# A change to a kernel

A Trainium2 kernel in Tile. Each change is traced through the code before it is run; then its result is given, and at the end why.

## The inputs

From the reference program:

~~~python
D_MODEL = 1024
BATCH = 1
SEQ = 256
DEPTH = 1
GLA_HEADS = 4
GLA_DK = 64
GLA_DV = 128
GLA_GATE_RANK = 16
GLA_GATE_TEMP = 16.0
GLA_CHUNK = 64
SWA_HEADS = 8
SWA_KV_HEADS = 2
SWA_HEAD_DIM = 64
SWA_WINDOW = 128
SWA_BLOCK = 128
PEER_HEADS = 8
PEER_N_KEYS = 128
PEER_N_EXPERTS = PEER_N_KEYS * PEER_N_KEYS
PEER_QUERY_DIM = 256
PEER_TOPK = 16
PEER_TOKEN_BLOCK = 128
RMS_EPS = 1e-6
GLA_QK_WIDTH = GLA_HEADS * GLA_DK
GLA_WIDTH = GLA_HEADS * GLA_DV
SWA_WIDTH = SWA_HEADS * SWA_HEAD_DIM
SWA_KV_WIDTH = SWA_KV_HEADS * SWA_HEAD_DIM
MIX_WIDTH = GLA_WIDTH + SWA_WIDTH
IN_WIDTH = 2 * GLA_QK_WIDTH + GLA_WIDTH + GLA_GATE_RANK + GLA_WIDTH + SWA_WIDTH + 2 * SWA_KV_WIDTH
DEPTH_2 = 2
N_HEADS = 8
HEAD_DIM = D_MODEL // N_HEADS
Q_LORA = 256
KV_LORA = 128
IDX_HEADS = 8
IDX_DIM = 64
IDX_TOPK_MAX = 256
N_KV_GROUPS = 2
HEADS_PER_GROUP = N_HEADS // N_KV_GROUPS
CMP_LEN = 32
CMP_STRIDE = 16
CMP_HID = 256
SLC_BLK = 64
N_SLC_MAX = 16
WIN = 512
D_FF = 4 * D_MODEL
Q_BLK = 128
def setup_inputs(seed=0):
    out = dict(first_inputs(seed))
    for name, value in second_inputs(seed + 1).items():
        if name != "x":
            out[name + "_2"] = value
    return out
def setup_inputs(seed=0):
    import zlib
    import numpy as np
    out = dict(_drawn_inputs(seed))
    spreads = {}
    factors = {'norm2_g': 3.291,
     'b_gla_alpha': 2.944,
     'gla_norm_g': 3.818,
     'swa_norm_g': 3.269,
     'g_attn_2': 2.708,
     'g_mlp_2': 15.709,
     'a_g_q_lat_2': 3.11,
     'a_g_kv_lat_2': 8.0,
     'a_g_k_idx_2': 3.164,
     'g_kv_shared_2': 200.0,
     'cmp_pos_k_2': 28.37,
     'g_final_2': 175.449,
     'cmp_pos_v_2': 64.0}
    for name, (base, spread) in spreads.items():
        noise = np.random.default_rng([zlib.crc32(name.encode()), seed]).standard_normal(out[name].shape)
        drawn = base * np.exp(spread * noise) if base else spread * noise
        out[name] = __import__('jax').numpy.asarray(drawn.astype(out[name].dtype))
    for name, factor in factors.items():
        out[name] = (out[name] * factor).astype(out[name].dtype)
    return out
~~~

## The kernel

This version passes the check below. Parts that the changes do not touch are left out, as marked.

~~~python
import functools
import itertools
from contextlib import ExitStack
import numpy as np
import concourse.bass as bass
import concourse.tile as tile
from concourse import mybir
F32 = mybir.dt.float32
F32R = mybir.dt.float32r
U32 = mybir.dt.uint32
AF = mybir.ActivationFunctionType
ALU = mybir.AluOpType
# ... lines 13 to 15 left out
P = 128
T = 256
D = 1024
KC = D // P
# ... lines 20 to 36 left out
class Kernel:
    def __init__(self, ctx, tc, ins):
        self.tc, self.nc, self.ins = tc, tc.nc, ins
        self.ctx = ctx
        self.cpool = ctx.enter_context(tc.tile_pool(name="consts", bufs=1))
        self.ring = ctx.enter_context(tc.tile_pool(name="ring", bufs=1))
        self.small = ctx.enter_context(tc.tile_pool(name="small", bufs=4))
        self.psum = ctx.enter_context(tc.tile_pool(name="psum", bufs=8, space=PSUM))
# ... lines 45 to 75 left out
    def weight(self, name, *idx, last=False):
        n = self.used
        assert self.order[n][:2] == (name, idx), (self.order[n], name, idx)
        self.prefetch(1 if last else 1 + self.ahead)
        if last:
# ... lines 81 to 92 left out
    def load(self, pool, src, shape, name, dtype=F32, **kw):
        t = pool.tile(shape, dtype, name=name, **kw)
        self.nc.sync.dma_start(t, src)
        return t
    def bcast_row(self, pool, src, n, name, **kw):
        return self.load(pool, bass.AP(tensor=src.tensor, offset=src.offset, ap=[[0, P], [1, n]]), [P, n], name, **kw)
    def sumsq(self, src, out, scale=1.0):
        n = src.shape[-1]
        junk = self.small.tile([P, 512], F32, name="sq_junk", tag="sq_junk", bufs=1)
        self.nc.scalar.activation(junk[:, :n], src, AF.Square, scale=scale, accum_out=out)
# ... lines 103 to 106 left out
    def rstd(self, ssq, n, cols):
        v = self.small.tile([P, 4], F32, name="rstd_v")
        self.nc.vector.tensor_scalar(v[:, :cols], ssq, 1.0 / n, EPS, op0=ALU.mult, op1=ALU.add)
        return self.power(v[:, :cols], cols)
    def x_meansq(self, x=None, eps=EPS, tts=(0, 1)):
# ... lines 112 to 120 left out
        nc.vector.tensor_scalar(v, v, 1.0 / D, eps, op0=ALU.mult, op1=ALU.add)
# ... lines 122 to 137 left out
    def scaled_split(self, p, gain, out, k):
        nc = self.nc
        hi, lo = out
        for kk in range(2):
            c = gain[:, kk:kk + 1]
            nc.scalar.activation(hi[:, k + kk], p[:, kk], AF.Copy, scale=c)
            nc.vector.scalar_tensor_tensor(lo[:, k + kk], p[:, kk], c, hi[:, k + kk].bitcast(F32),
                                           op0=ALU.mult, op1=ALU.subtract)
    def modulated_T(self, pool, steps, gs, shift, out, natural):
        nc = self.nc
        hi, lo = out
        xr = pool.tile([P, 2, D], F32, name="x_normed")
        ps = []
        def meansq(tt):
            ms = self.x_meansq(tts=(tt,))
            return self.power(ms, 1)
        def norm(tt, r):
            if tt == 0:
                nc.vector.tensor_scalar(xr[:, tt], self.x[:, tt], r, None, op0=ALU.mult)
            else:
                nc.vector.tensor_scalar(xr[:, tt, :512], self.x[:, tt, :512], r, None, op0=ALU.mult)
                nc.scalar.activation(xr[:, tt, 512:], self.x[:, tt, 512:], AF.Copy, scale=r)
            for k in range(KC):
                if tt == 0 and k % 2 == 0:
                    ps.append(self.ps().rearrange("p (k t) -> p k t", k=2))
                nc.tensor.transpose(ps[k // 2][:, k % 2, tt * P:(tt + 1) * P], xr[:, tt, k * P:(k + 1) * P], self.ident)
        low = []
        for tt, h in steps:
            if (tt, h) == (1, 0):
                r = meansq(0)
                self.prefetch(1, low)
            elif (tt, h) == (1, 1):
                norm(0, r)
        norm(1, meansq(1))
        low.pop()()
        full = {}
        for k in range(0, KC + 2, 2):
            if k < KC:
                f = full[k] = pool.tile([P, 2, T], F32, name="h_full", tag="h_full", bufs=4)
                p, g, s = ps[k // 2], gs[:, k:k + 2], shift[:, k:k + 2]
                nc.scalar.activation(f[:, 0], p[:, 0], AF.Identity, scale=g[:, 0:1], bias=s[:, 0:1])
                nc.vector.tensor_scalar(f[:, 1], p[:, 1], g[:, 1:2], s[:, 1:2], op0=ALU.mult, op1=ALU.add)
            if k:
                self.split(full[k - 2], hi[:, k - 2:k], lo[:, k - 2:k])
        def back():
            for tt, h in itertools.product(range(2), range(2)):
                p = self.ps()
                for k in range(4):
                    f = full[4 * h + k - k % 2][:, k % 2]
                    nc.tensor.transpose(p[:, k * P:(k + 1) * P], f[:, tt * P:(tt + 1) * P], self.ident)
                (nc.vector.tensor_copy if h else nc.scalar.copy)(natural[:, tt, h * 512:(h + 1) * 512], p)
        return back
# ... lines 190 to 202 left out
    def stationary_steps(self, name, tiles, hT, evac):
        tiles = [j if isinstance(j, tuple) else (j,) for j in tiles]
        for j0 in range(0, len(tiles), 2):
            js = tiles[j0:j0 + 2]
            p = self.ps().rearrange("p (j t) -> p j t", j=2)
            for i, j in enumerate(js):
                hi, lo = self.weight(name, *j)
                for k in range(KC):
                    s = slice(k * P, (k + 1) * P)
                    self.mm3(p[:, i], (hi[:, s], lo[:, s]), (hT[0][:, k], hT[1][:, k]), k == 0, k == KC - 1)
# ... lines 213 to 216 left out
    def stationary(self, name, tiles, hT, evac, fill=lambda: None):
        for _ in self.stationary_steps(name, tiles, hT, evac):
            fill()
    def moving_steps(self, name, chunks, hT, evac, calm=None):
        p = [[self.ps() for _ in range(2)] for _ in range(2)]
        for n, c in enumerate(chunks):
            idx = c if isinstance(c, tuple) else (c,)
            w = self.weight(name, *idx, last=n >= len(chunks) - (calm or self.calm))
            last = self.moving_step(p, (hT[0][:, idx[-1]], hT[1][:, idx[-1]]), n, len(chunks), w)
            if n < len(chunks) - 1:
                yield
            for tt, h in last:
                evac(tt, h, p[tt][h])
                yield tt, h
    def moving(self, name, chunks, hT, evac):
        for _ in self.moving_steps(name, chunks, hT, evac):
            pass
    def moving_step(self, p, x, k, n, w):
# ... lines 235 to 239 left out
        def products(tt, h, kk, a, b):
            x, w = parts[kk]
            self.nc.tensor.matmul(p[tt][h], x[a][:, tt * P:(tt + 1) * P], w[b][:, h * 512:(h + 1) * 512],
                                  start=(kk == 0 and a == 0 and b == 0), stop=(kk == n - 1 and a == 1))
        if k < n - 1:
            for tt, (a, b), h in itertools.product(range(2), passes, range(2)):
                products(tt, h, k, a, b)
            return ()
        def banks():
            for tt, h in itertools.product(range(2), range(2)):
                for kk, (a, b) in itertools.product((k - 1, k), passes):
                    products(tt, h, kk, a, b)
                yield tt, h
        return banks()
    def add_to_x(self, tt, h, p, scale=None):
        s = slice(h * 512, (h + 1) * 512)
        if scale is None:
            self.nc.vector.tensor_add(self.x[:, tt, s], self.x[:, tt, s], p)
        else:
            self.nc.vector.scalar_tensor_tensor(self.x[:, tt, s], p, scale[:, tt:tt + 1], self.x[:, tt, s],
                                                op0=ALU.mult, op1=ALU.add)
    def col_to_row(self, col, n):
        p = self.ps()
        for k in range(n // P):
            self.nc.tensor.transpose(p[:, k * P:(k + 1) * P], col[:, k:k + 1].to_broadcast([P, P]), self.ident)
        return p[:, :n]
    def gated_add(self, pool, out, x, p, gate):
        t = pool.tile([P, 512], F32, name="gated", tag="gated", bufs=2)
        self.nc.vector.tensor_mul(t, p, gate)
        self.nc.vector.tensor_add(out, x, t)
    def ada_dot(self, pool, j, bufs):
        nc = self.nc
        w = pool.tile([P, D], F32, name="w_ada", tag="w_ada", bufs=bufs)
        nc.sync.dma_start(w, self.ins["w_ada"][j])
# ... lines 274 to 279 stand in the diff
                for i in range(2):
# ... lines 281 to 293 stand in the diff
        nc.sync.dma_start(self.ident, ins["c_ident"])
        for tt in range(2):
            nc.sync.dma_start(self.x[:, tt], ins["x"][tt])
        nc.sync.dma_start(b_ada, ins["b_ada"])
        nc.sync.dma_start(g12, ins["norm_g"])
        nc.sync.dma_start(self.wal, ins["w_gla_alpha"])
        bal = ins["b_gla_alpha"]
        nc.sync.dma_start(self.bal, bass.AP(tensor=bal.tensor, offset=bal.offset, ap=[[0, P], [1, T]]))
        b1 = tmp.tile([P, KC], F32, name="b_scale")
        nc.vector.tensor_scalar(b1, b_ada[:, KC:2 * KC], 1.0, None, op0=ALU.add)
        r = self.power(self.x_meansq(), 2)
        diag = tmp.tile([P, 2, P], F32, name="diag_r")
        for tt in range(2):
            nc.vector.tensor_scalar(diag[:, tt], self.ident, r[:, tt:tt + 1], None, op0=ALU.mult)
        out = [self.ps().rearrange("p (j t) -> p j t", j=2) for _ in range(4)]
        px = [self.ps().rearrange("p (k t) -> p k t", k=2) for _ in range(KC // 2)]
        def columns(k):
            self.ada_dot(tmp, KC + k, 8)
            self.ada_dot(tmp, k, 8)
            gs, shift = self.mod[:, KC + k:KC + k + 1], self.mod[:, k:k + 1]
            nc.vector.scalar_tensor_tensor(gs, gs, b1[:, k:k + 1], g12[:, 0, k:k + 1], op0=ALU.add, op1=ALU.mult)
            nc.vector.tensor_add(shift, shift, b_ada[:, k:k + 1])
            for tt in range(2):
                nc.tensor.matmul(px[k // 2][:, k % 2, tt * P:(tt + 1) * P], self.x[:, tt, k * P:(k + 1) * P], diag[:, tt],
                                 start=True, stop=True)
        full = [tmp.tile([P, 2, T], F32, name=f"h_full{i}") for i in range(KC // 2)]
        def products(k):
            f = full[k // 2][:, k % 2]
            nc.scalar.activation(f, px[k // 2][:, k % 2], AF.Identity, scale=self.mod[:, KC + k:KC + k + 1],
                                 bias=self.mod[:, k:k + 1])
            w = self.whole_weight("w_in_a", k)
            for j in range(8):
                nc.tensor.matmul(out[j // 2][:, j % 2], w[:, j * P:(j + 1) * P], f, start=(k == 0 and j % 2 == 0),
                                 stop=(k == KC - 1 and j % 2 == 1))
            if k % 2:
                self.split(full[k // 2], hT[0][:, k - 1:k + 1], hT[1][:, k - 1:k + 1])
        columns(0)
        for k in range(KC):
            if k < KC - 1:
                columns(k + 1)
            products(k)
        self.prefetch(2)
        return out
    def mod_col(self, s):
        return self.mod[:, s * KC:(s + 1) * KC]
    def scale_gain(self, s, gain):
        m = self.mod_col(s)
        self.nc.vector.scalar_tensor_tensor(m, m, 1.0, gain, op0=ALU.add, op1=ALU.mult)
        return m
    def gate_row(self, pool, s, name):
        row = pool.tile([P, D], F32, name=name)
        for h in range(2):
# ... lines 346 to 355 stand in the diff
            nc.scalar.activation(self.cact, self.cact, AF.Silu)
            self.mod = self.cpool.tile([P, 48], F32, name="mod")
            self.b_ada = self.cpool.tile([P, 48], F32, name="b_ada")
            hT = self.pair(hpool, "hT")
            g12 = pool.tile([P, 2, KC], F32, name="norm_g")
            self.wal = pool.tile([16, T], F32, name="wal")
            self.bal = pool.tile([P, T], F32, name="bal")
            with tc.tile_pool(name="mod_h", bufs=1, side="right", reuse_waits="tile") as tmp:
                first = self.first_products(tmp, g12, hT)
            qT = pool.tile([P, 2, T], F32, name="gq")
            kT = pool.tile([P, 2, T], F32, name="gk")
            sqT = pool.tile([P, 4, T], F32, name="sq")
            skT = pool.tile([P, T], F32, name="sk")
            svT = pool.tile([P, T], F32, name="svT")
            alr = pool.tile([16, T], F32, name="alr")
            v = pool.tile([P, 2, 512], F32, name="gv")
            r = pool.tile([P, 2, 512], F32, name="gr")
            y = pool.tile([P, 2, D], F32, name="ycat")
            def evac(js, p):
                for i, j in enumerate(js):
                    q = p[:, i]
                    if j == 0:
                        nc.vector.tensor_copy(alr, q[:16])
                    elif j < 3:
                        nc.scalar.activation(qT[:, j - 1], q, AF.Copy, scale=0.125)
                    elif j < 5:
                        nc.vector.tensor_copy(kT[:, j - 3], q)
                    elif j == 5:
                        nc.scalar.copy(skT, q)
                    elif j == 6:
                        nc.scalar.copy(svT, q)
                    else:
                        nc.scalar.activation(sqT[:, j - 7], q, AF.Copy, scale=0.125)
            def evac_m(tt, h, p):
                if h == 0:
                    nc.vector.tensor_copy(v[:, tt], p)
                else:
# ... lines 393 to 430 stand in the diff
            with tc.manual_schedule(engines={mybir.EngineType.DVE, mybir.EngineType.Activation}):
                for n in range(7):
# ... lines 433 to 446 stand in the diff
    def gla_log_decay(self, gp, alr, dot):
        nc = self.nc
        wal, bal = self.wal, self.bal
        a = gp.tile([P, 2, T], F32, name="log_a", bufs=1)
        z = gp.tile([P, 2, T], F32, name="z", bufs=1)
        e = gp.tile([P, 2, T], F32, name="ez", bufs=1)
        p = self.ps().rearrange("p (t c) -> p t c", t=2)
        for tt in range(2):
            nc.tensor.matmul(p[:, tt], alr[:, tt * P:(tt + 1) * P], wal, start=True, stop=True)
        with self.tc.manual_schedule(engines={mybir.EngineType.DVE}):
            nc.vector.tensor_add(z, p, bal[:, None, :].to_broadcast([P, 2, T]))
            nc.vector.scalar_tensor_tensor(e, z, -1.0, z, op0=ALU.mult, op1=ALU.min)
            for k in range(2):
                dot(k)
            nc.scalar.activation(e, e, AF.Exp)
            nc.scalar.activation(e, e, AF.Ln, bias=1.0)
            nc.vector.scalar_tensor_tensor(a, z, 0.0, e, op0=ALU.min, op1=ALU.subtract)
            parts = tuple(gp.tile([P, 2, T], F32R, name=f"log_a_{s}", bufs=1) for s in ("hi", "lo"))
            return parts, self.split(a, *parts)
    def gla_scores(self, gp, a, qT, kT, fill):
        nc, ins = self.nc, self.ins
        seg = gp.tile([P, 9, P], F32R, name="seg_r", bufs=1)
        nc.scalar.copy(seg, self.load(gp, ins["c_seg"], [P, 9, P], "seg", bufs=1))
        mask = self.load(gp, ins["c_gmask"], [P, 8, P], "gmask", bufs=1)
        S = [gp.tile([P, 2, 2, P], F32, name=f"gS{h}", bufs=1) for h in range(2)]
        S01 = [gp.tile([P, 2, P], F32, name=f"gSx{h}", bufs=1) for h in range(2)]
        for h in range(2):
            nc.gpsimd.memset(S[h], 0.0)
        def scores(h, ks, qs, pairs):
            ps = self.ps().rearrange("p (c i t) -> p c i t", c=2, i=2)
            rr = slice(h * 64, h * 64 + 64)
            for n, (c, c2) in enumerate(pairs):
                for i in range(2):
# ... lines 480 to 488 left out
        def decays(lv):
# ... lines 490 to 496 left out
            ex = gp.tile([P, 2, 2, T], F32, name="gex", bufs=1)
# ... lines 498 to 500 left out
        def decayed(lv):
# ... lines 502 to 504 left out
            Y = gp.tile([P, 2, T], F32, name="gY")
# ... lines 506 to 523 left out
    def gla_out(self, gp, S, S01, v, r, y):
        nc, ins = self.nc, self.ins
        gn = self.bcast_row(gp, ins["gla_norm_g"], 512, "gla_g", bufs=1)
        for tt in range(2):
            nc.vector.tensor_mul(r[:, tt], r[:, tt], gn)
        for tt in range(2):
# ... lines 530 to 539 left out
            for h in range(4):
                s = slice(h * P, (h + 1) * P)
                nc.vector.scalar_tensor_tensor(y[:, tt, s], po[:, h], rs[:, h:h + 1], r[:, tt, s],
                                               op0=ALU.mult, op1=ALU.mult)
    def swa_steps(self, sp, sqT, skT, svT, y):
        nc, ins = self.nc, self.ins
        dist = self.load(sp, ins["c_swa"], [P, T], "swa_dist")
# ... lines 547 to 549 left out
        for h in range(8):
            nc.scalar.activation(alibi[:, h], dist, AF.Copy, scale=2.0 ** -(h + 1))
# ... lines 552 to 557 left out
        def scores(b):
# ... lines 559 to 573 left out
            nc.vector.tensor_scalar(nm, mx, -1.0, None, op0=ALU.mult)
# ... lines 575 to 578 left out
            for h in range(8):
                nc.scalar.activation(sc[:, h], sc[:, h], AF.Exp, bias=nm[:, h:h + 1], accum_out=den[:, h:h + 1])
# ... lines 581 to 590 left out
        def values(b):
# ... lines 592 to 598 left out
            nc.vector.tensor_tensor(out=o, in0=po, in1=dens[b][:, :, None].to_broadcast([P, 8, 64]), op=ALU.mult)
# ... lines 600 to 603 left out
            nc.vector.scalar_tensor_tensor(y[:, b, 512:], of, rs[:, 0:1], gn, op0=ALU.mult, op1=ALU.mult)
# ... lines 605 to 607 left out
    def experts(self, pool, gpool, hT, h_nat):
        nc, ins, tc = self.nc, self.ins, self.tc
# ... lines 610 to 617 left out
        def outputs(tt, first, last, uvs, w):
            if first:
                po[tt] = [self.ps() for _ in range(2)]
            for i, uv in enumerate(uvs):
                d = pool.tile([P, P], F32, name="diag_w", tag="diag_w", bufs=4)
                nc.scalar.activation(d, self.ident, AF.Copy, scale=w[:, i:i + 1])
                for h in range(2):
                    nc.tensor.matmul(po[tt][h], d, uv[:, D + h * 512:D + (h + 1) * 512], start=first and i == 0,
                                     stop=last and i == len(uvs) - 1)
        with tc.manual_schedule(engines={mybir.EngineType.DVE, mybir.EngineType.Activation, mybir.EngineType.Pool}):
            queries, route = self.route(pool, hT)
            groups = [(tt, h) for tt in range(2) for h in range(8)]
            routes = {0: route(*groups[0])}
            late = self.late_modulation(junk)
            halves = []
            for k in range(KC // 2):
                t = pool.tile([P, 2 * D], F32, name="uv", tag="uv", bufs=EXPERT_TILES)
                for i in range(2):
                    nc.sync.dma_start(t[:, i * D:(i + 1) * D], ins["w_ada"][5 * KC + 2 * k + i])
# ... lines 637 to 639 left out
            for w in halves[:2]:
                next(late)(w)
# ... lines 642 to 649 left out
            for w in halves[2:]:
                next(late)(w)
            for n in range(len(groups)):
# ... lines 653 to 658 left out
                w = pool.tile([P, SLOTS], F32, name="expert_w", bufs=3)
                mine = uvs.pop(n)
                starts = [0, 4, 8, 10, 12, 14, 15] if n == len(groups) - 1 else [0, 4, 8, 12]
                batches = [slice(i, j) for i, j in zip(starts, starts[1:] + [SLOTS])]
                weighed = 0
                def weigh(c):
                    nc.vector.tensor_tensor(out=w[:, c], in0=act[:, c], in1=state["gate"][:, c], op=ALU.mult)
                    outputs(tt, n % 8 == 0 and c.start == 0, n % 8 == 7 and c.stop == SLOTS, mine[c], w[:, c])
                for s in range(SLOTS):
                    if n == 0:
                        next(queries, None)
                    if more:
                        next(routes[n + 1][1], None)
                        if s >= 4:
                            next(routes[n + 1][1], None)
                    nc.vector.scalar_tensor_tensor(junk, mine[s][:, :D], 1.0, h_nat[:, tt], op0=ALU.mult, op1=ALU.mult,
                                                   accum_out=a[:, s:s + 1])
                    c = next((c for c in batches if c.stop == s + 1), None)
                    if c is not None:
                        nc.scalar.activation(act[:, c], a[:, c], AF.Gelu)
                    c = batches[weighed]
                    if c.stop + min(2, c.stop - c.start) == s + 1:
                        weigh(c)
                        weighed += 1
                    if s == (0 if n == 0 else ROUTED) and more:
                        for _ in routes[n + 1][1]:
                            pass
                        uvs[n + 1] = [gather(routes[n + 1][0]["idx"], s) for s in range(SLOTS)]
                for c in batches[weighed:]:
                    weigh(c)
            m = self.mod_col(5)
            nc.vector.tensor_add(m, m, self.b_ada[:, 5 * KC:])
            gate2 = self.gate_row(gpool, 5, "gate2")
# ... lines 692 to 698 stand in the diff
        def top16(src, vals, idx):
            nc.vector.max(out=vals[:, :8], in_=src)
            yield
            nc.vector.max_index(out=idx[:, :8], in_max=vals[:, :8], in_values=src)
            nc.vector.match_replace(out=src, in_to_replace=vals[:, :8], in_values=src, imm_value=-3e38)
            yield
            nc.vector.max(out=vals[:, 8:], in_=src)
            nc.vector.max_index(out=idx[:, 8:], in_max=vals[:, 8:], in_values=src)
            yield
        waiting = []
        def queries(js, p):
            q = rp.tile([P, 2, T], F32, name="pq", bufs=2)
            nc.scalar.copy(q, p)
            waiting.append((js, q))
        def scores(js, q):
            for i, n in enumerate(js):
                ps = self.ps().rearrange("p (t n) -> p t n", t=4)
                for tt in range(2):
                    nc.tensor.matmul(ps[:, tt], q[:, i, tt * P:(tt + 1) * P], keys[:, n % 2], start=True, stop=True)
                nc.scalar.copy(s_all[:, :, n], ps[:, :2])
        def head_steps():
            for n, _ in enumerate(self.stationary_steps("w_peer_q", range(16), hT, queries)):
                if waiting and (n == 1 or n % 2 == 0):
                    scores(*waiting.pop())
                yield
            scores(*waiting.pop())
            yield
        def group(tt, h):
            state = {}
            def steps():
                new = lambda name, shape, dt=F32: rp.tile([P] + shape, dt, name=name, bufs=3)
                top, topi = new("top_v", [2, 16]), new("top_i", [2, 16], U32)
                for side in range(2):
                    yield from top16(s_all[:, tt, 2 * h + side], top[:, side], topi[:, side])
                cand = new("cand", [16, 16])
                nc.vector.tensor_tensor(out=cand, in0=top[:, 0, :, None].to_broadcast([P, 16, 16]),
                                        in1=top[:, 1, None, :].to_broadcast([P, 16, 16]), op=ALU.add)
                yield
                best, besti = new("best_v", [16]), new("best_i", [16], U32)
                yield from top16(cand.rearrange("p a b -> p (a b)"), best, besti)
                neg, den, gate = new("gate_neg", [1]), new("gate_den", [1]), new("gate", [16])
                nc.vector.tensor_scalar(neg, best[:, :1], -1.0, None, op0=ALU.mult)
                nc.scalar.activation(gate, best, AF.Exp, bias=neg, accum_out=den)
                rank, rankf, topf = new("rank", [2, 16], U32), new("rank_f", [2, 16]), new("top_f", [2, 16])
                nc.vector.tensor_scalar(rank[:, 0], besti, 4, None, op0=ALU.logical_shift_right)
                nc.vector.tensor_scalar(rank[:, 1], besti, 15, None, op0=ALU.bitwise_and)
                nc.vector.tensor_copy(rankf, rank)
                nc.vector.tensor_copy(topf, topi)
                yield
                oh = rp.tile([P, 2, 16, 16], F32, name="lookup", bufs=2)
                bc = lambda t: t.to_broadcast([P, 2, 16, 16])
                nc.vector.tensor_tensor(out=oh, in0=bc(rankf[:, :, :, None]), in1=bc(iota[:, None, None, :]),
                                        op=ALU.is_equal)
                yield
                nc.vector.tensor_tensor(out=oh, in0=oh, in1=bc(topf[:, :, None, :]), op=ALU.mult)
                yield
                key, idx = new("key", [2, 16]), new("idx", [16], U32)
                nc.vector.tensor_reduce(key, oh, axis=AX.X, op=ALU.add)
                nc.vector.scalar_tensor_tensor(idx, key[:, 0], float(P), key[:, 1], op0=ALU.mult, op1=ALU.add)
                yield
                nc.vector.reciprocal(den, den)
                nc.vector.tensor_scalar(gate, gate, den, None, op0=ALU.mult)
                state.update(idx=idx, gate=gate)
                yield
            return state, steps()
        return head_steps(), group
    def run(self, out):
        nc, ins, tc = self.nc, self.ins, self.tc
        pool = lambda name, **kw: tc.tile_pool(name=name, bufs=1, reuse_waits="tile", **kw)
        with ExitStack() as late:
# ... lines 769 to 777 stand in the diff
            x_old = [self.x[:, tt, h * 512:(h + 1) * 512] for tt in range(2) for h in range(2)]
            xpool = self.ctx.enter_context(pool("x2"))
            self.x = xpool.tile([P, 2, D], F32, name="x_res")
            self.gains = self.load(xpool, ins["gains"], [P, 4, KC], "gains")
            self.distance_bias(xpool)
        self.latent_attention(xpool, (x_old, po, gate2), late)
        self.ahead, self.calm = 5, 2
        self.mlp(xpool, 0, 0)
        self.sparse_attention(xpool)
        self.mlp(xpool, 1, 3, out)
    def bias_rows(self, pool, dpool):
        nc, ins = self.nc, self.ins
        self.bias_dram = dpool.tile([8, P, 384], F32, name="bias_dram")
        rb = pool.tile([33, 8], F32, name="rel_bias")
        nc.gpsimd.memset(rb[32:33], NEG)
        nc.sync.dma_start(rb[:32], ins["rel_bias"])
        oh = self.load(pool, ins["c_bucket"], [33, 384], "bucket")
        rep = pool.tile([33, 8, 16], F32, name="rel_bias16")
        nc.vector.tensor_copy(rep, rb[:, :, None].to_broadcast([33, 8, 16]))
        p = self.ps()
        nc.tensor.matmul(p[:, :384], rep.rearrange("p h r -> p (h r)"), oh, start=True, stop=True)
        row = pool.tile([P, 384], F32, name="bias_row")
        nc.scalar.copy(row, p[:, :384])
        nc.sync.dma_start(self.bias_dram.rearrange("h (r c) j -> (h r) c j", c=8),
                          row[:, None, :].to_broadcast([P, 8, 384]))
    def distance_bias(self, pool):
        self.bias = pool.tile([P, 8, T], F32, name="bias")
        d = self.bias_dram
        self.nc.sync.dma_start(self.bias, bass.AP(tensor=d.tensor, offset=d.offset + P - 1,
                                                  ap=[[383, P], [P * 384, 8], [1, T]]))
    def softmax_rows(self, L, mx, weight=None, floor=None):
        nc = self.nc
        n = L.shape[1]
        if floor is None:
            nc.vector.tensor_scalar(mx, mx, -1.0, None, op0=ALU.mult)
        else:
            nc.vector.tensor_scalar(mx, mx, floor, -1.0, op0=ALU.max, op1=ALU.mult)
        den = self.small.tile([P, 4], F32, name="sm_den", bufs=8)[:, :n]
        for i in range(n):
            nc.scalar.activation(L[:, i], L[:, i], AF.Exp, bias=mx[:, i:i + 1], accum_out=den[:, i:i + 1])
# ... lines 818 to 822 left out
        for i in range(n):
            last = nc.vector.tensor_scalar(L[:, i], L[:, i], den[:, i:i + 1], None, op0=ALU.mult)
        return last
    def add_max(self, out, in0, in1, mx):
        self.nc.vector.tensor_tensor_reduce(out=out, in0=in0, in1=in1, scale=1.0, scalar=-3e38, op0=ALU.add, op1=ALU.max,
                                            accum_out=mx)
# ... lines 829 to 841 left out
    def latents(self, pool, pr, g, eps, rx, lat, latT, widx, absorbed):
# ... lines 843 to 855 left out
        def squares(parts):
            ms = self.small.tile([P, len(parts), 2], F32, name="lat_ms", bufs=2)
            for i, (s0, n) in enumerate(parts):
                self.sumsq(raw[:, 0, s0:s0 + n], ms[:, i, 0:1], n ** -0.5)
                q = raw[:, 1, s0:s0 + n]
                nc.vector.scalar_tensor_tensor(junk[:, :n], q, 1.0 / n, q, op0=ALU.mult, op1=ALU.mult,
                                               accum_out=ms[:, i, 1:2])
# ... lines 863 to 867 left out
        def normed(r, s0, n, to):
            for tt in range(2):
                nc.vector.scalar_tensor_tensor(lat[:, tt, to:to + n], raw[:, tt, s0:s0 + n], r[:, tt:tt + 1],
                                               g[:, s0:s0 + n], op0=ALU.mult, op1=ALU.mult)
# ... lines 872 to 884 left out
        for to in (384, 448):
            normed(r[:, 2:], 384, 64, to)
        normed(r, 256, 128, 256)
        last = transposed((3, 2), nc.vector.tensor_copy)
        nc.scalar.copy(*copies[2])
        nc.scalar.copy(*copies[3])
        for tt in range(2):
            nc.vector.tensor_scalar(widx[:, tt], raw[:, tt, 448:456], rx[:, tt:tt + 1], 8.0 ** -0.5 * 64.0 ** -0.5,
                                    op0=ALU.mult, op1=ALU.mult)
        return first, last
    def block_end(self, pool, parts, late, hT, products):
# ... lines 896 to 903 left out
        for n, (tt, h, s) in enumerate(banks):
# ... lines 905 to 907 left out
            nc.gpsimd.tensor_tensor(out=xg[:, tt, s], in0=xp[:, tt, s], in1=fg[:, s], op=ALU.mult)
            for k in range(4 * h, 4 * h + 4):
                nc.tensor.transpose(ps[k // 2][:, k % 2, tt * P:(tt + 1) * P], xp[:, tt, k * P:(k + 1) * P], self.ident)
        late.close()
        for n, (tt, h, s) in enumerate(banks):
            self.scaled_split(ps[n], self.end_gain[:, 0, 2 * n:2 * n + 2], hT, 2 * n)
# ... lines 914 to 925 left out
    def latent_attention(self, xpool, parts, late):
        nc, ins, tc = self.nc, self.ins, self.tc
        early = ExitStack()
        with tc.tile_pool(name="latents", bufs=1, reuse_waits="tile") as lpool, ExitStack() as rest:
            pool = early.enter_context(tc.tile_pool(name="block_end", bufs=1, reuse_waits="tile"))
            hT = self.pair(xpool, "hT")
            g = self.bcast_row(lpool, ins["a_gains"], 448, "lat_g")
            wqi = self.load(lpool, ins["a_w_q_idx"], [P, 2, 512], "wqi")
            wuq = self.load(lpool, ins["a_w_uq"], [P, 8, T], "wuq")
            wuk = self.load(lpool, ins["a_w_uk"], [P, 8, P], "wuk")
            pr = []
            def products(k2):
                if not pr:
                    pr.extend(self.ps() for _ in range(2))
                hi, lo = self.weight("a_w_in", k2, last=k2 > 2)
                for kk in range(2):
                    k = 2 * k2 + kk
                    s = slice(kk * 456, (kk + 1) * 456)
                    for tt in range(2):
                        t = slice(tt * P, (tt + 1) * P)
                        self.mm3(pr[tt][:, :456], (hT[0][:, k, t], hT[1][:, k, t]), (hi[:, s], lo[:, s]),
# ... lines 947 to 951 left out
            with tc.manual_schedule(engines={mybir.EngineType.DVE, mybir.EngineType.Activation}):
                self.ahead = 1
                rn, var = self.block_end(pool, parts, late, hT, products)
# ... lines 955 to 957 left out
                nc.vector.tensor_scalar(eps, var, EPS, None, op0=ALU.mult)
                ready = self.latents(pool, pr, g, eps, rx, lat, latT, widx, (wuq, wuk, w_abs))
                for tt in range(2):
                    nc.scalar.activation(self.x[:, tt], self.x[:, tt], AF.Copy, scale=rn[:, tt:tt + 1])
            early.close()
            self.big = self.ctx.enter_context(tc.tile_pool(name="big_ring", bufs=1, side="right", reuse_waits="tile"))
            pool = rest.enter_context(tc.tile_pool(name="dsa", bufs=1, reuse_waits="tile"))
            cneg = self.load(pool, ins["c_causal"], [P, T], "c_causal")
            wuv = self.load(pool, ins["a_w_uv"], [P, 8, P], "wuv")
            def proj(w, n, evac):
                for j in range(0, n, 2):
# ... lines 969 to 973 left out
                    last = evac(j, p)
                return last
# ... lines 976 to 978 left out
            for qb in (1, 0):
# ... lines 980 to 983 left out
                for h0, half in itertools.product(range(0, 8, 2 * per), range(2)):
# ... lines 985 to 992 left out
                    for i, h in enumerate(heads):
                        nc.vector.scalar_tensor_tensor(w, rl[:, i], widx[:, qb, h:h + 1], prev, op0=ALU.mult, op1=ALU.add)
# ... lines 995 to 1001 left out
            for qb in range(2):
                nc.vector.tensor_scalar(keepers[qb], keepers[qb], -2e38, NEG, op0=ALU.is_gt, op1=ALU.mult)
            qa = pool.tile([P, 8, T], F32, name="q_abs")
            projected = proj(w_abs, 8, lambda j, p: nc.scalar.activation(qa[:, j:j + 2], p, AF.Copy, scale=float(128.0 ** -0.5)))
# ... lines 1006 to 1019 left out
            oT = self.pair(xpool, "hT")
            groups = [(h0, qb) for h0 in (0, 4) for qb in (1, 0)]
            weights, weights_T, done = {}, {}, {}
            def softmax(n):
                h0, qb = groups[n]
                L = weights[n] = pool.tile([P, 4, P * (qb + 1)], F32, name="dsa_L", tag=f"dsa_L{qb}", bufs=2)
# ... lines 1026 to 1046 left out
            ops = {"S": softmax, "T": transposed, "V": values, "U": heads_out, "W": lambda n: next(steps), "P": weights_ready}
            steps = self.moving_steps("a_w_o", range(KC), oT, self.add_to_x)
            for o in "S1 T1 S0 V1 T0 S3 V0 U0 S2 P0 T3 W0 V3 T2 W1 V2 W2 U4 W3".split():
                ops[o[0]](int(o[1]))
            for _ in steps:
                pass
    def mlp(self, xpool, layer, gain, out=None):
        nc, ins, tc = self.nc, self.ins, self.tc
        with tc.tile_pool(name="mlp", bufs=1, reuse_waits="tile") as pool:
            hT = self.pair(xpool, "hT")
            self.x_T([(self.gains[:, gain], hT)])
# ... lines 1058 to 1068 left out
            self.stationary("w_up", [(layer, j) for j in range(32)], hT, evac)
            steps = self.moving_steps("w_down", [(layer, k) for k in range(32)], u,
                                      lambda tt, h, p: self.add_to_x(tt, h, p, rx2))
            if out is not None:
                self.finish(pool, steps, out)
            for _ in steps:
                pass
    def sparse_attention(self, xpool):
        nc, ins, tc = self.nc, self.ins, self.tc
        with tc.tile_pool(name="nsa", bufs=1, reuse_waits="tile") as pool:
            hkv, hq = self.pair(xpool, "hT"), self.pair(pool, "h_q")
# ... lines 1080 to 1087 left out
            w2 = self.load(pool, ins["cmp_w2"], [P, 2, 2, P], "cmp_w2")
            pos = self.load(pool, ins["cmp_pos"], [P, 2, 32], "cmp_pos")
            cm = self.load(pool, ins["c_cmp"], [P, 2, 15], "cmp_mask")
# ... lines 1091 to 1121 left out
            for tt in range(2):
                nc.scalar.activation(vs[:, tt], pv[tt], AF.Copy, scale=rx[:, tt:tt + 1])
# ... lines 1124 to 1162 left out
            oT = self.pair(xpool, "hT")
            def scores(n):
# ... lines 1165 to 1167 left out
                L = weights[n] = pool.tile([P, 4, S], F32, name="nsa_L", tag=f"nsa_L{qb}", bufs=2)
# ... lines 1169 to 1192 left out
            def cmp_scores(g):
# ... lines 1194 to 1201 left out
                L = L4.rearrange("p t h n -> p (t h) n")
# ... lines 1203 to 1211 left out
                nc.vector.tensor_tensor(out=den.rearrange("p (t h) -> p t h", t=2),
                                        in0=den.rearrange("p (t h) -> p t h", t=2), in1=gate(g, 0), op=ALU.mult)
                nc.vector.tensor_tensor(out=L, in0=L, in1=den[:, :, None].to_broadcast([P, 8, 15]), op=ALU.mult)
            def cmp_transposed(g):
                L = weights.pop(("c", g))
# ... lines 1217 to 1222 left out
            def evac_q(js, p):
                for i, j in enumerate(js):
                    if j == 0:
                        nc.vector.tensor_mul(gT, p[:24, i], rrow[:24])
                    else:
                        nc.vector.scalar_tensor_tensor(qT[:, j - 1], p[:, i], float(128.0 ** -0.5), rrow,
                                                       op0=ALU.mult, op1=ALU.mult)
# ... lines 1230 to 1234 left out
            ops = {"T": transposed, "S": scores, "V": values, "c": cmp_transposed, "C": cmp_scores,
                   "W": lambda n: next(steps)}
            steps = self.moving_steps("b_w_o", range(KC), oT, self.add_to_x)
# ... lines 1238 to 1241 left out
            for _ in steps:
# ... lines 1243 to 1245 left out
    def finish(self, pool, steps, out):
# ... lines 1247 to 1249 left out
        for tt, h in (s for s in steps if s):
# ... lines 1251 to 1260 left out
        for tt in (1, 0):
            y = self.x[:, tt]
            nc.scalar.activation(y[:, :512], xg[tt][:, :512], AF.Copy, scale=r[tt])
            nc.sync.dma_start(out[tt][:, :512], y[:, :512])
            nc.vector.tensor_scalar(y[:, 512:], xg[tt][:, 512:], r[tt], None, op0=ALU.mult)
# ... lines 1266 to 1298 left out
def _arrays(inp):
# ... lines 1300 to 1304 left out
    a["w_ada"] = g["w_ada"][0].T.reshape(48, P, D)
    a["b_ada"] = col(g["b_ada"])
# ... lines 1307 to 1319 left out
    a["keys"] = np.stack([g["peer_keys_1"][0].T, g["peer_keys_2"][0].T], axis=1)
# ... lines 1321 to 1354 left out
    ins = {k: nc.dram_tensor(f"in_{k}", v.shape, mybir.dt.from_np(v.dtype), kind="ExternalInput").ap()
           for k, v in arrays.items()}
# ... lines 1357 to 1361 left out
~~~

## The check

Each version is built for the chip and then run in the instruction-level simulator with its race detector on. The run must end, and the outputs must be finite and agree with the reference within bounds. A version can fail by a data race, a semaphore race, a deadlock, NaN or inf, wrong values, a read of memory that it has not written, or a refusal by the build. The simulator fills memory that was never written with NaN and refuses most reads of bytes that still belong to an earlier tile. Tile gives a tile its slot at its first write; tiles of one tag take their slots in the order in which the code first writes them, while other ready work may be reordered; a deadlock over slots is found when the kernel is built.

## Change 1, to the kernel above

~~~diff
--- before.py
+++ after.py
@@ -274,6 +274,12 @@
         junk = pool.tile([P, D], F32, name="ada_junk", tag="ada_junk", bufs=1)
         nc.vector.scalar_tensor_tensor(junk, w, 1.0, self.cact, op0=ALU.mult, op1=ALU.mult,
                                        accum_out=self.mod[:, j:j + 1])
+    def ada_sum(self, pool, j, bufs):
+        nc = self.nc
+        w = pool.tile([P, D], F32, name="w_ada", tag="w_ada", bufs=bufs)
+        nc.sync.dma_start(w, self.ins["w_ada"][j])
+        nc.gpsimd.tensor_tensor(out=w, in0=w, in1=self.cact, op=ALU.mult)
+        nc.scalar.activation(w, w, AF.Copy, accum_out=self.mod[:, j:j + 1])
     def late_modulation(self, junk):
         for k in range(0, KC, 2):
             def columns(w, k=k):
@@ -281,13 +287,6 @@
                     self.nc.vector.scalar_tensor_tensor(junk, w[:, i * D:(i + 1) * D], 1.0, self.cact, op0=ALU.mult,
                                                         op1=ALU.mult, accum_out=self.mod[:, 5 * KC + k + i:5 * KC + k + i + 1])
             yield columns
-    def modulation(self, pool, which, bufs=3):
-        nc = self.nc
-        for s in which:
-            for k in range(KC):
-                self.ada_dot(pool, s * KC + k, bufs)
-            m = self.mod[:, s * KC:(s + 1) * KC]
-            nc.vector.tensor_add(m, m, self.b_ada[:, s * KC:(s + 1) * KC])
     def first_products(self, tmp, g12, hT):
         nc, ins = self.nc, self.ins
         b_ada = self.b_ada
@@ -346,10 +345,11 @@
             p = self.col_to_row(self.mod_col(s)[:, 4 * h:4 * h + 4], 512)
             self.nc.scalar.copy(row[:, h * 512:(h + 1) * 512], p)
         return row
-    def mixer(self, hpool, mid, npool):
+    def mixer(self, hpool, mid, dpool, npool):
         nc, ins, tc = self.nc, self.ins, self.tc
         with tc.tile_pool(name="mix", bufs=1) as pool:
             self.x = mid.tile([P, 2, D], F32, name="x_mid")
+            self.keys = hpool.tile([P, 2, P], F32, name="keys")
             c = ins["c"]
             self.cact = hpool.tile([P, D], F32, name="c_act")
             nc.sync.dma_start(self.cact, bass.AP(tensor=c.tensor, offset=c.offset, ap=[[0, P], [1, D]]))
@@ -393,38 +393,41 @@
                     nc.scalar.activation(r[:, tt], p, AF.Silu)
             with tc.tile_pool(name="gla", bufs=2, side="right", reuse_waits="tile") as gp:
                 evac((0, 1), first[0])
-                a, last = self.gla_log_decay(gp, alr, lambda k: self.ada_dot(pool, 2 * KC + k, 3))
+                a, last = self.gla_log_decay(gp, alr, lambda k: self.ada_sum(pool, 2 * KC + k, 3))
                 for i in range(1, 4):
                     evac((2 * i, 2 * i + 1), first[i])
                 sq = self.stationary_steps("w_in_s", range(3), hT, lambda js, p: evac([8 + j for j in js], p))
                 vr = self.moving_steps("w_in_m", range(KC), hT, evac_m)
+                nc.sync.dma_start(self.keys, ins["keys"])
+                with tc.tile_pool(name="rel", bufs=1) as rpool:
+                    self.bias_rows(rpool, dpool)
                 with tc.tile_pool(name="swa", bufs=1) as sp:
                     swa = self.swa_steps(sp, sqT, skT, svT, y)
-                    dots = iter(range(2 * KC + 2, 3 * KC))
+                    dots = itertools.chain(range(2 * KC + 2, 3 * KC), range(4 * KC, 5 * KC), range(3 * KC, 4 * KC))
                     order = iter([{"q": sq, "s": swa, "v": vr}[c] for c in "qqqsvsvsvsvsvsvvvvvv"])
                     counts = iter("122222222")
                     def fill():
                         for g in itertools.islice(order, int(next(counts))):
                             next(g)
-                        for j in itertools.islice(dots, 1):
+                        for j in itertools.islice(dots, 2):
                             with tc.issue_after(last.ins):
-                                self.ada_dot(pool, j, 3)
+                                self.ada_sum(pool, j, 3)
                     fill()
                     S, S01 = self.gla_scores(gp, a, qT, kT, fill)
                     for g in order:
                         next(g)
-                    m = self.mod_col(2)
-                    nc.vector.tensor_add(m, m, self.b_ada[:, 2 * KC:3 * KC])
+                        for j in itertools.islice(dots, 1):
+                            self.ada_sum(pool, j, 3)
+                    for s in (2, 4, 3):
+                        m = self.mod_col(s)
+                        nc.vector.tensor_add(m, m, self.b_ada[:, s * KC:(s + 1) * KC])
                 yT = self.pair(hpool, "hT")
                 self.split_T(y, yT, (4, 6))
                 self.gla_out(gp, S, S01, v, r, y)
             gate1 = self.gate_row(pool, 2, "gate1")
             self.end_gain = self.load(self.cpool, ins["end_gains"], [P, 2, KC], "end_gain")
             nc.vector.tensor_mul(self.end_gain[:, 0], self.end_gain[:, 0], self.end_gain[:, 1])
-            self.modulation(pool, (4,))
             self.scale_gain(4, g12[:, 1])
-            for k in range(4):
-                self.ada_dot(pool, 3 * KC + k, 3)
             half = lambda h: slice(h * 512, (h + 1) * 512)
             steps = self.moving_steps("w_out", W_OUT_ORDER, yT, lambda tt, h, p: self.gated_add(
                 pool, self.x[:, tt, half(h)], self.x[:, tt, half(h)], p, gate1[:, half(h)]), 3)
@@ -433,14 +436,10 @@
                     next(steps)
                     if n == 3:
                         self.split_T(y, yT, (0, 2))
-                    if n < 4:
-                        self.ada_dot(pool, 3 * KC + 4 + n, 3)
-                m = self.mod_col(3)
-                nc.vector.tensor_add(m, m, self.b_ada[:, 3 * KC:4 * KC])
                 hT = self.pair(hpool, "hT")
                 h_nat = npool().tile([P, 2, D], F32, name="h_nat")
                 with tc.tile_pool(name="mod_h2", bufs=1, side="right", reuse_waits="tile") as tmp:
-                    back = self.modulated_T(tmp, steps, self.mod_col(4), m, hT, h_nat)
+                    back = self.modulated_T(tmp, steps, self.mod_col(4), self.mod_col(3), hT, h_nat)
                     self.prefetch(2)
                     back()
         return hT, h_nat
@@ -692,7 +691,7 @@
         return [po[0], po[1]], gate2
     def route(self, rp, hT):
         nc, ins = self.nc, self.ins
-        keys = self.load(rp, ins["keys"], [P, 2, P], "keys")
+        keys = self.keys
         iota = rp.tile([P, 16], F32, name="iota16")
         nc.gpsimd.iota(iota, pattern=[[1, 16]], base=0, channel_multiplier=0, allow_small_or_imprecise_dtypes=True)
         s_all = rp.tile([P, 2, 16, P], F32, name="key_scores")
@@ -769,9 +768,7 @@
             dpool = self.ctx.enter_context(pool("dram", space=DRAM))
             mid = late.enter_context(pool("x_mid", side="right"))
             with pool("h") as hpool:
-                hT, h_nat = self.mixer(hpool, mid, lambda: late.enter_context(pool("h_natural", side="right")))
-                with pool("rel") as rpool:
-                    self.bias_rows(rpool, dpool)
+                hT, h_nat = self.mixer(hpool, mid, dpool, lambda: late.enter_context(pool("h_natural", side="right")))
                 gpool = late.enter_context(pool("gates", side="right"))
                 with pool("experts") as epool:
                     po, gate2 = self.experts(epool, gpool, hT, h_nat)
~~~

### Trace

**Step 1. Hunks in order.**
- `ada_sum` is new. It uses tag `w_ada` ([P,1024] F32, 4096 B per partition), a DMA load, an in-place Pool multiply by `self.cact`, and a ScalarE Copy with `accum_out` into `mod[:, j]`.
- `modulation` is removed.
- `mixer` takes `dpool`; `self.keys` ([P,2,P], 1024 B) comes from `hpool`.
- The GLA/SWA section: the decay callback becomes `ada_sum`; keys are loaded; `bias_rows` runs in a pool `rel`; `dots` becomes a chain of three ranges; `fill` takes two columns; the drain loop takes one; biases are added for sections 2, 4 and 3.
- After `gate1`: the `modulation` call and four `ada_dot` calls are removed.
- The `w_out` loop: four `ada_dot` calls and the bias add for section 3 are removed; the shift is passed as `self.mod_col(3)`.
- `route` reads `self.keys`; `run` passes `dpool` and loses its `rel` block.

**Step 2. Is `ada_sum` legal?** `nc.gpsimd.tensor_tensor(out=w, in0=w, in1=self.cact, op=ALU.mult)` has all operands in SBUF, and Pool is barred from PSUM. Input and output have identical elements, so each is read before its own write. `nc.scalar.activation(w, w, AF.Copy, accum_out=...)` sums along the free dimension; the Trainium skill's ScalarE tables page says the accumulator output adds fp32 results along the free dim. `sumsq` uses the same output form with one [P,1] column. DMA, Pool and ScalarE touch one tile, so Tile emits the waits. Legal.

**Step 3. Does `issue_after(last.ins)` still bind?** It adds an edge only to traced instructions on `last`'s engine. The old dot was on VectorE; `ada_sum` has DMA, Pool and ScalarE instructions. If `last` is a VectorE instruction, nothing is constrained. That edge served ordering only; data dependencies come from the tiles.

**Step 4. Keys and bias rows.** `nc.sync.dma_start(self.keys, ins["keys"])` writes the whole tile before `route` reads it, and `experts` runs inside `with pool("h") as hpool`, so the slot is alive. `bias_rows(rpool, dpool)` allocates about 32 + 1536 + 512 + 1536 B, and `rel` closes before `swa` opens. `bias_dram` lives in `dpool`, opened on `self.ctx` before the mixer. Its one PSUM tile is evacuated by `nc.scalar.copy(row, p[:, :384])`. SBUF growth is small, and `ada_junk` no longer comes from `pool`.

**Step 5. Which modulation columns must exist?** KC = 8.
- Sections 0 and 1 (columns 0–15) are written by `columns(k)` in `first_products`.
- Columns 16 and 17 come from `dot(0)`, `dot(1)` in `gla_log_decay`.
- `dots` is `range(18, 24)` (6), `range(32, 40)` (8), `range(24, 32)` (8): 22 columns, the last being 31.
- Columns 40–47 come from `late_modulation`.

The removed blocks formerly wrote 32–39, 24–27 (`3 * KC + k`, k < 4) and 28–31 (`3 * KC + 4 + n`). Everything now depends on the iterator being drained.

**Step 6. Is `dots` drained?** The order string is `qqqsvsvsvsvsvsvvvvvv`: three q; then s and v alternating, with six s; and a final run of six v.

Check by generators: `vr` has 8 chunks. For n = 0..6 it yields once each (7); at n = 7 it yields only per bank (4), giving 11. The string has five v between the s letters plus six at the end, which is 11, just what the last evacuation needs. Length is 3 + 6 + 11 = 20.

`counts` is `"122222222"`: the first fill takes 1 from `order`, every later one 2. Each fill takes 2 from `dots`.
- Trip 1: order 1, columns 18, 19.
- Trip 2: order 3, columns 20, 21.
- Trip 4: order 7, columns 32, 33 (six of section 2 used in trips 1–3).
- Trip 9: order 17, 18 columns used; the last two are 26, 27 (14 columns end section 4; trips 8 and 9 give 24–27).

**Step 7. The drain loop.** With nine fills, `for g in order:` has 20 − 17 = 3 trips left. `islice(dots, 1)` takes columns 28, 29, 30, and then `order` is exhausted. Total: 21.

The calls of `fill` inside `gla_scores` are in lines left out. Does the number matter? For f fills the columns are 2f from fills, and the remainder of `order` is 20 − (2f − 1) = 21 − 2f, so the sum is 21 for every f up to nine. More than nine would exhaust `counts`. The total is 21 against 22 whatever f is, so column 31 stays in the iterator.

**Step 8. Does another line write column 31?** The loop after the drain has no further islice over `dots`. `for s in (2, 4, 3)` reaches s = 3: `m = self.mod_col(3)` is `mod[:, 24:32]`, and `nc.vector.tensor_add(m, m, self.b_ada[:, 24:32])` reads it. `self.mod` is one [P,48] tile from `cpool`, and no printed line initialises it. The removed `self.ada_dot(pool, 3 * KC + 4 + n, 3)` at n = 3 was the writer of column 31. So the add reads 4 bytes per partition that were never written, filled with NaN.

**Step 9. Where it would go next.** `modulated_T` uses `shift[:, k:k + 2]` at k = 6 and adds `s[:, 1:2]`, column 31, to the last eighth of the features. That value enters `hT` and `h_nat`, then the routing scores and experts. The first event remains the VectorE read in the bias add.

**Step 10. Remaining places.** Section 4 is complete when `scale_gain(4, g12[:, 1])` reads it: columns 32–39 finish by trip 7 or within the drain, and the bias add precedes it. Section 2 is complete before `gate_row(pool, 2, "gate1")`. Slots of `w_ada` rotate over three buffers, each freed after its ScalarE sum, with no cyclic consumer.

**Step 11. Weighing.** The in-place Pool product, the moved keys and the moved bias rows all close. The iterator count does not: 21 columns are issued for 22 needed, independent of schedule, and the section 3 bias add reads column 31 before any write. The forecast is a read of never-written memory.

Verdict before the run: it reads memory that it has not written, or goes out of bounds (chance of passing: 6 in 100).

### Result

The version read memory that it had not written, or went out of bounds.

~~~text
RuntimeError: Attempt to read data for sbuf tensor mod_86 (id: 11) accessed memory that's partially uninitialized
~~~

## Trying a fix

Step 8 found this fault. The message names the SBUF tensor `mod_86`, the tile behind `self.mod`; "partially uninitialized" fits one missing column, 31, in the section 3 bias add. The repair must empty `dots` before the `for s in (2, 4, 3)` adds, whatever the number of fills.

~~~diff
--- before.py
+++ after.py
@@ -419,4 +419,6 @@
                         for j in itertools.islice(dots, 1):
                             self.ada_sum(pool, j, 3)
+                    for j in dots:
+                        self.ada_sum(pool, j, 3)
                     for s in (2, 4, 3):
                         m = self.mod_col(s)
~~~

The new loop takes whatever the chain still holds, column 31 alone by the count, so all 22 columns are traced before the three bias adds. It reuses the tag `w_ada` with its three buffers, so no space is added, and each buffer waits only for its own ScalarE sum. The remaining risk is a fault that the first stop hid: the moved `bias_rows`, the earlier keys, or rounding of the new sums. None shows in the printed lines. Chance of passing: 88 in 100.

The patched version passed the check.

The pass confirms that issuing the leftover column before the bias adds removes the stop, and that it hid no second fault in the simulator; the patched version was not run on a chip. This cures the fault, since the missing sum is computed. It keeps the whole change and adds only column 31's own work and the waits that its tiles need; by the count, that column is issued after the drain loop, directly before the bias adds. The printed lines show no second place to mend.

## Why change 1 failed

The deciding rule is that every column is written before it is read; it comes from the code and the message. Before the change, `self.ada_dot(pool, 3 * KC + 4 + n, 3)` at n = 3 wrote the last column of section 3 ahead of that section's bias add. A chip would be harmed (not run): by the code, stale SBUF bytes plus the bias would become the shift of the last 128 features.

The trace in hindsight. The forecast was right, by the real cause. Step 7 decided it, with "The total is 21 against 22 whatever f is"; steps 5 and 8 supplied the 22 columns and the reading add, and all three hold. Step 6 assumed nine fills, of which only the first call is printed; step 7 removed that dependence. The patched version settles, for the simulator only, the doubts on the in-place Pool product, the `accum_out` sum, the moved keys and the moved bias rows.

To carry over. When separate loops are merged into one iterator drained by `islice` at several places, add up the items taken over all trips against its length. Then check that the last item is written before the first read of the whole range.
